# A change to a kernel

A Trainium2 kernel in raw Bass. Each change is traced through the code before it is run; then its result is given, and at the end why.

## The inputs

From the reference program:

~~~python
D_MODEL = 1024
BATCH = 1
SEQ = 512
DEPTH = 1
D_MIX = D_MODEL
D_POOL = D_MIX // 2
POOL_WINDOWS = (2, 4, 8, 16)
N_POOL_GROUPS = len(POOL_WINDOWS)
POOL_GROUP = D_POOL // N_POOL_GROUPS
D_SSM = D_MIX - D_POOL
SSM_GROUP = 16
N_SSM_GROUPS = D_SSM // SSM_GROUP
SSM_STATE = 64
N_DIR = 2
DT_MIN = 0.001
DT_MAX = 0.1
N_EXPERT_GROUPS = 4
EXPERTS_PER_GROUP = 8
TOP_K_IN_GROUP = 2
D_EXPERT = D_MODEL // 4
D_PLE = 256
RMS_EPS = 1e-6
kernel_name = 'hymba_pool_s5_hmoe_block'
F32 = jnp.float32
~~~

The reference program's inputs, by name, type and shape:

~~~text
x: float32 [1, 512, 1024]
p: float32 [1, 1, 512, 256]
g_mix: float32 [1, 1024]
w_in: float32 [1, 1024, 1024]
pool_w: float32 [1, 4, 128, 128]
pool_scale: float32 [1, 512]
ssm_a_re: float32 [1, 2, 32, 64]
ssm_a_im: float32 [1, 2, 32, 64]
ssm_log_dt: float32 [1, 2, 32]
ssm_b_re: float32 [1, 2, 32, 64, 16]
ssm_b_im: float32 [1, 2, 32, 64, 16]
ssm_c_re: float32 [1, 2, 32, 16, 64]
ssm_c_im: float32 [1, 2, 32, 16, 64]
ssm_d: float32 [1, 512]
glu_w: float32 [1, 512, 512]
glu_b: float32 [1, 512]
w_out: float32 [1, 1024, 1024]
g_ffn: float32 [1, 1024]
router_grp_w: float32 [1, 1024, 4]
router_grp_b: float32 [1, 4]
router_exp_w: float32 [1, 4, 1024, 8]
router_exp_b: float32 [1, 4, 8]
exp_w_gate: float32 [1, 4, 8, 1024, 256]
exp_w_up: float32 [1, 4, 8, 1024, 256]
exp_w_down: float32 [1, 4, 8, 256, 1024]
g_ple: float32 [1, 1024]
ple_gate_w: float32 [1, 1024, 1024]
ple_gate_b: float32 [1, 1024]
ple_proj_w: float32 [1, 256, 1024]
g_final: float32 [1024]
~~~

## The kernel

This version passes the check below. Parts that the changes do not touch are left out, as marked.

~~~python
from contextlib import ExitStack
import concourse.bass as bass
import numpy as np
from concourse import mybir
ALU = mybir.AluOpType
ACT = mybir.ActivationFunctionType
AX = mybir.AxisListType
F32 = mybir.dt.float32
I32 = mybir.dt.int32
P = 128
T = 512
DM = 1024
NT = T // P
KC = DM // P
DP = 512
WINDOWS = (2, 4, 8, 16)
PAD = 8
PW_ = T + 2 * PAD
G = 32
CH = 16
NS = 64
L = 8
NCH = T // L
GB = 8
NB = G // GB
NG = 4
NEG = 8
NE = NG * NEG
DE = 256
DPLE = 256
EPS = 1e-6
CAP = 64
ROUNDS = T // CAP
PIECE = 2048
NPIECE = 22
LOADS = 8
YBUF = 3
XBUF = 2
TWO_PI = 6.283185307179586
PI_LO = 3.1415925
# ... lines 41 to 43 left out
ROUND = 12582912.0
EMPTY = 2 * T
# ... lines 46 to 64 left out
C_ID, C_TRI, C_ONE, C_EDGE, C_NUM, C_LOW, C_PAIR, C_HALF, C_PLACE, C_END = (
    0, 128, 256, 384, 448, 480, 488, 496, 497, 625)
def at(t, parts, off, dims):
    p0, p1 = parts
    width = t.shape[1]
    return bass.AP(t, p0 * width + off, [[width, p1 - p0]] + [list(d) for d in dims])
def dr(a, off, dims):
    return bass.AP(a.tensor, off, [list(d) for d in dims])
def least(eng, sem, value):
    if isinstance(value, int) and value <= 0:
        return
    eng.wait_ge(sem, value)
class Chain:
    def __init__(self, eng, sem):
        self.eng, self.sem, self.n = eng, sem, 0
    def do(self, ins):
        ins.then_inc(self.sem, 1)
        self.n += 1
        return self.n
    def settle(self):
        self.eng.wait_ge(self.sem, self.n)
def build(nc, A, out):
    ctx = ExitStack()
    with ctx:
        def sb(name, width, dt=F32):
            return ctx.enter_context(nc.sbuf_tensor(name, [P, width], dt))
        def sem(name):
            return ctx.enter_context(nc.semaphore(name))
        def scratch(name, shape, dt=F32):
            return nc.dram_tensor(name, shape, dt, kind="Internal").ap()
        ALL = (0, P)
        FWD, BWD = (0, NS), (NS, P)
# ... lines 97 to 101 left out
        zbuf = sb("zbuf", NB * T + 4 * PW_)
        cst = sb("cst", C_END)
        rw = sb("rw", KC * (NG + NE))
        vec = sb("vec", 24 + 20)
# ... lines 106 to 118 left out
        bank = [ctx.enter_context(nc.psum_tensor(f"bank{k}", [P, 512], F32)) for k in range(8)]
        V_MIX, V_FFN, V_PLE, V_POOL, V_D, V_GLU = 0, 8, 36, 24, 28, 32
# ... lines 121 to 123 left out
        R_CW, R_CWN = 0, 4608
        R_U = 9216
        R_BB, R_BBI = R_U + 2048, R_U + 2048 + 528
        R_CL = R_BB + 1056
        R_W = R_CL + 1024
        R_T = R_W + 2048
        R_X = R_T + 4096
        R_CRAW = R_CW
        R_K = R_W
        R_PW = R_T
        R_PC = R_PW + 18 * G
        R_CS, R_CD = R_PC + 27 * G, R_PC + 27 * G + 512
        R_TMP = R_CD + 512
        R_GLU = R_T
        R_Y = R_U
        R_YC = R_X
        R_ZG = R_X + 2048
        R_LAM = R_X
        R_BRAW = R_X + 2560
        assert R_TMP + 1152 <= R_X and R_X + 65 * 64 <= 12 * PIECE
        B_KB, KB = 0, 48
        M_WT, M_XO, M_XN = 0, 0, 0
        M_PT, M_PW = 4096, 4096 + 2 * PW_
        M_XT, M_SG, M_HT, M_Y, M_XG = 0, 2048, 2304, 2560, 4096
        Z_SSM, Z_POOL = 0, NB * T
        Q = {}
# ... lines 150 to 168 left out
        ld_x = [sem(f"ld_x{t}") for t in range(NT)]
        ld_wout0, ld_wout1, ld_glu, ld_ppw, ld_wple, ld_fin = (
            sem(n) for n in ("ld_wout0", "ld_wout1", "ld_glu", "ld_ppw", "ld_wple", "ld_fin"))
        gu_ready = [sem(f"gu_ready{k}") for k in range(LOADS)]
        down_ready = [sem(f"down_ready{k}") for k in range(LOADS)]
        h_stored, h_back = sem("h_stored"), sem("h_back")
        dve_step, pool_step = sem("dve_step"), sem("pool_step")
        ss_done, rms_root, rstd_done, turned_ps, ut_done = (
            sem(n) for n in ("ss_done", "rms_root", "rstd_done", "turned_ps", "ut_done"))
        xn_done, vec_done = sem("xn_done"), sem("vec_done")
        c_ps, c_done, lam_dt, lam_arg, lam_exp, lam_red, lam_sin, lam_done, lam_ps = (
            sem(n) for n in ("c_ps", "c_done", "lam_dt", "lam_arg", "lam_exp", "lam_red", "lam_sin",
                             "lam_done", "lam_ps"))
        ld_gain, kb_done = sem("ld_gain"), sem("kb_done")
        pow_done, pin_done = sem("pow_done"), sem("pin_done")
        win_ps, zs_done, zs_stored = sem("win_ps"), sem("zs_done"), sem("zs_stored")
        u_ready = [sem(f"u_ready{m}") for m in range(NB)]
        w_built, wt_ps, wt_done, e_ps, e_done = (
            sem(n) for n in ("w_built", "wt_ps", "wt_done", "e_ps", "e_done"))
        cw_built, k_ps, k_done, k_stored, toep_ready, tu_done = (
            sem(n) for n in ("cw_built", "k_ps", "k_done", "k_stored", "toep_ready", "tu_done"))
        zp_ps, zp_done, diff_done, a_ps, a_done, wo0_ps, wo0_sb, wo0_done = (
            sem(n) for n in ("zp_ps", "zp_done", "diff_done", "a_ps", "a_done", "wo0_ps", "wo0_sb", "wo0_done"))
# ... lines 192 to 207 left out
        ld_pairs = [sem(f"ld_pairs{t}") for t in range(NT)]
        comb, ld_wple1, gate_ps, gate_in, gate_sb, gated, fin_done = (
            sem(n) for n in ("comb", "ld_wple1", "gate_ps", "gate_in", "gate_sb", "gated", "fin_done"))
        stored, half_root = sem("stored"), sem("half_root")
        ident = at(cst, ALL, C_ID, [[1, P]])
        ident32 = at(cst, (0, 32), C_ID, [[1, 32]])
        B_PIN, B_TMP, B_WT = 2, 3, 4
        E_BANK = (6, 6, 6, 4)
        PS_A2, PS_T1, PS_T2 = 0, 4 * G, 6 * G
        K_BANK = (2, 1, 6, 7, 4, 5)
        Y_BANK, A_BANK = (0, 1, 2, 4), (5, 6, 7)
        YT_BANK, G_BANK = (3, 0, 5, 1), (2, 4, 7, 6)
        XO_CUT = (0, 12, 24, 36, 48, 58, NCH)
        ZP_ORDER, M_ORDER = (3, 2, 1, 0), (0, 2, 1, 3)
        def y_split(b):
            return (at(ring, ALL, R_Y + b // 2 * 2 * T + b % 2 * 4 * CH, [[CH, 4], [P, L], [1, CH]]),
                    at(bank[Y_BANK[b]], ALL, 0, [[P, 4], [CH, L], [1, CH]]))
        PP_BANK = (0, 2, 6, 7)
        ROOT3 = tuple(NT + t + 1 for t in range(NT))
        ROOT4 = tuple(2 * NT + t + 1 for t in range(NT))
        def place(p):
            i = p % NPIECE
            return ((ring, i * PIECE) if i < 12 else (big, (i - 12) * PIECE) if i < 16 else
                    (zbuf, (i - 16) * PIECE) if i < 18 else (h, (i - 18) * PIECE) if i < 20 else (ut, (i - 20) * PIECE))
        E_RN, E_SG, E_O = 2 * PIECE, 4 * PIECE, 2 * PIECE
        E_PPW, E_PIN, E_PPT = 10 * PIECE, 11 * PIECE, 11 * PIECE + NT * DPLE
        E_WPLE = (8 * PIECE, 0)
        O_SLOT = 9 * PIECE
        M_GF, M_BP = 4096, 5120
# ... lines 237 to 242 left out
        def vcol(c):
            return at(vec, ALL, c, [[1, 1]])
        def lam(k):
            return at(ring, (0, G), R_LAM + k * P, [[1, P]])
        def most(eng):
            return eng.value_load(at(flag, (0, 1), 0, [[1, 1]]), min_val=0, max_val=T)
        def load_piece(eng, e, k, to, done):
            w = (wg_d, wu_d, wd_d)[k]
            eng.dma_start(at(to[0], ALL, to[1], [[1, PIECE]]),
                          w[e].rearrange("(p j) f -> p (j f)", p=P)).then_inc(done, 16)
        def weights(eng, p):
            e, k = p // 3, p % 3
            load_piece(eng, e, k, place(p), gu_ready[e % LOADS] if k < 2 else down_ready[e % LOADS])
        @block.sync
        def _(sp):
# ... lines 258 to 260 left out
            sp.dma_start(at(big, ALL, 0, [[DP, KC], [1, DP]]),
                         dr(A["w_in"], DP, [[KC * DM, P], [DM, KC], [1, DP]])).then_inc(ld_win0, 16)
            for n, name in enumerate(("ssm_b_re", "ssm_b_im")):
                for d in range(2):
# ... lines 265 to 272 left out
            for n, name in enumerate(("pool_scale", "ssm_d", "glu_b")):
                sp.dma_start(at(vrow, (4 * n, 4 * n + 4), 0, [[1, P]]),
                             dr(A[name], 0, [[P, 4], [1, P]])).then_inc(ld_vec, 16)
            sp.dma_start(at(vec, ALL, V_FFN, [[1, KC]]), dr(A["g_ffn"], 0, [[KC, P], [1, KC]])).then_inc(ld_vec, 16)
            sp.dma_start(at(vrow, (12, 20), 0, [[1, P]]), dr(A["g_ple"], 0, [[P, KC], [1, P]])).then_inc(ld_vec, 16)
            sp.dma_start(at(big, ALL, KC * DP, [[DP, KC], [1, DP]]),
                         dr(A["w_in"], 0, [[KC * DM, P], [DM, KC], [1, DP]])).then_inc(ld_win1, 16)
            sp.wait_ge(turned_ps, 1)
            sp.dma_start(at(moe, ALL, M_PW, [[P, 4], [1, P]]),
# ... lines 282 to 292 left out
            for m in range(NB):
                sp.wait_ge(zs_done, m + 1)
                for g in range(GB):
                    sp.dma_start(dr(z_d, (m * GB + g) * NCH, [[G * NCH, CH], [CH * G * NCH, L], [1, NCH]]),
# ... lines 297 to 299 left out
                sp.dma_start(at(ring, ALL, R_U + m * T, [[1, T]]),
                             dr(z_d, m * T, [[G * NCH, P], [1, T]])).then_inc(u_ready[m], 16)
            sp.wait_ge(k_ps, 6)
            sp.dma_start(at(big, ALL, 0, [[DM, 4], [1, DM]]),
# ... lines 304 to 314 left out
            for s in range(L):
                sp.dma_start(at(ring, (CH * s, CH * s + CH), R_T, [[P, G], [1, P]]),
                             dr(k_d, (L - 1 - s) * CH, [[15 * CH, CH], [CH * 15 * CH, G], [1, P]])
                             ).then_inc(toep_ready, 16)
            sp.wait_ge(zp_ps, NB)
            sp.dma_start(at(big, ALL, 4 * DM, [[DM, 4], [1, DM]]),
                         dr(A["w_out"], 4 * P * DM, [[DM, P], [P * DM, 4], [1, DM]])).then_inc(ld_wout1, 16)
            sp.wait_ge(tu_done, 1)
            sp.dma_start(at(ring, ALL, R_GLU, [[DP, 4], [1, DP]]),
                         dr(A["glu_w"], 0, [[DP, P], [P * DP, 4], [1, DP]])).then_inc(ld_glu, 16)
            sp.wait_ge(y_ps, NB)
            for p in range(4):
# ... lines 327 to 368 left out
            def load_gate(half, done):
                sp.dma_start(at(ring, ALL, E_WPLE[half], [[512, KC], [1, 512]]),
                             dr(A["ple_gate_w"], half * 512, [[DM, P], [P * DM, KC], [1, 512]])).then_inc(done, 16)
# ... lines 372 to 396 left out
        def _(act):
            def copy(o, i, signal):
                act.activation(o, i, ACT.Copy).then_inc(signal, 1)
            def mean_root(src, junk, ss, t, done):
                act.activation(junk, src, ACT.Square, accum_out=at(small, ALL, ss + t, [[1, 1]])).then_inc(done, 1)
            def warm(k, function=ACT.Sqrt):
                act.activation(at(small, ALL, S_WARM + k, [[1, 1]]), at(small, ALL, S_EPS, [[1, 1]]), function)
            def take(j, gain):
                act.activation(at(ut, ALL, j * T, [[1, T]]), bank[j][:, :], ACT.Copy, scale=vcol(gain + j)
                               ).then_inc(ut_done, 1)
            act.dma_start(at(vec, ALL, V_MIX, [[1, KC]]), dr(A["g_mix"], 0, [[KC, P], [1, KC]])).then_inc(ld_gain, 16)
            for n, name in enumerate(("ssm_a_re", "ssm_a_im")):
                act.dma_start(at(ring, (0, G), R_LAM + n * P, [[NS, 2], [1, NS]]),
                              dr(A[name], 0, [[NS, G], [G * NS, 2], [1, NS]])).then_inc(ld_small, 16)
            for d in range(2):
                act.dma_start(at(ring, (0, G), R_LAM + 2 * P + d, [[1, 1]]),
                              dr(A["ssm_log_dt"], d * G, [[1, G], [1, 1]])).then_inc(ld_small, 16)
            act.wait_ge(eps_set, 1)
            warm(0, ACT.Sqrt)
# ... lines 416 to 423 left out
                           ACT.Exp).then_inc(lam_dt, 1)
            act.wait_ge(lam_arg, 1)
            act.activation(lam(4), lam(3), ACT.Exp).then_inc(lam_exp, 1)
            warm(1, ACT.Sin)
            act.wait_ge(lam_red, 1)
            act.activation(lam(8), lam(7), ACT.Sin).then_inc(lam_sin, 1)
            act.activation(lam(9), lam(7), ACT.Sin, scale=0.5).then_inc(lam_sin, 1)
            act.wait_ge(turned_ps, 1)
            act.wait_ge(ld_gain, 16)
            for j in range(0, KC, 2):
                take(j, V_MIX)
            def zs_out(m):
                act.wait_ge(win_ps, m + 1)
                copy(at(zbuf, ALL, Z_SSM + m * T, [[1, NCH], [NCH, L]]),
                     at(bank[m % 2], ALL, 0, [[L, NCH], [1, L]]), zs_done)
            zs_out(0)
            act.wait_ge(pow_done, 1)
            for ri in range(2):
                pw = R_PW + ri * 9 * G
                copy(at(bank[B_PIN], FWD, ri * L * G, [[G, L], [1, G]]),
                     at(ring, FWD, pw + 7 * G, [[-G, L], [1, G]]), pin_done)
                copy(at(bank[B_PIN], BWD, ri * L * G, [[1, L * G]]), at(ring, BWD, pw, [[1, L * G]]), pin_done)
            act.wait_ge(c_ps, 1)
            act.activation(at(ring, ALL, R_CL, [[1, 512]]), bank[4][:, :], ACT.Copy).then_inc(c_done, 1)
            act.activation(at(ring, ALL, R_CL + 512, [[1, 512]]), bank[5][:, :], ACT.Copy, scale=-1.0
                           ).then_inc(c_done, 1)
            act.activation(at(vec, ALL, V_POOL, [[1, 20]]), bank[6][:, 0:20], ACT.Copy).then_inc(vec_done, 1)
            def wt_out(b, hb):
                act.wait_ge(wt_ps, 2 * b + hb + 1)
                if b >= 2:
                    act.wait_ge(e_ps, b - 1)
                for ri in range(2):
                    copy(at(moe, ALL, M_WT + (b % 2) * 2048 + ri * 1024 + hb * 512, [[1, 512]]),
                         bank[B_WT + ri][:, :], wt_done)
            def e_out(b):
                act.wait_ge(e_ps, b + 1)
                src = bank[E_BANK[b]]
                copy(at(ring, FWD, R_X + 64 + b * GB, [[1, GB], [64, NCH]]),
                     at(src, FWD, 0, [[NCH, GB], [1, NCH]]), e_done)
                copy(at(ring, BWD, R_X + 64 * NCH + b * GB, [[1, GB], [-64, NCH]]),
                     at(src, BWD, 0, [[NCH, GB], [1, NCH]]), e_done)
            def zp_out(i):
                act.wait_ge(zp_ps, i + 1)
                copy(at(zbuf, ALL, Z_POOL + ZP_ORDER[i] * PW_ + PAD, [[1, T]]), bank[i % 2][:, :], zp_done)
            def xo_out(c):
                a, b = XO_CUT[c:c + 2]
                act.wait_ge(scan_b, b - 2)
                copy(at(moe, FWD, M_XO + a, [[NCH, 2 * G], [1, b - a]]),
                     at(ring, FWD, R_X + 64 * a, [[1, 2 * G], [64, b - a]]), xo_fwd)
                if b < NCH:
                    copy(at(moe, BWD, M_XO + NCH - b, [[NCH, 2 * G], [1, b - a]]),
                         at(ring, BWD, R_X + 64 * (b - 1), [[1, 2 * G], [-64, b - a]]), xo_bwd)
            zs_out(1)
# ... lines 477 to 499 left out
            def a_out(i):
                m = ZP_ORDER[i]
                act.wait_ge(a_ps, i + 1)
                act.activation(at(ut, ALL, m * T, [[1, T]]), bank[A_BANK[i % 3]][:, :], ACT.Copy, scale=vcol(V_POOL + m)
                               ).then_inc(a_done, 1)
# ... lines 505 to 510 left out
            def wo0_out(n):
                act.wait_ge(wo0_ps, n + 1)
                least(act, wo0_done, n - 1)
                copy(at(moe, ALL, M_PT + (n % 2) * 512, [[1, 512]]), bank[A_BANK[n % 3]][:, :], wo0_sb)
# ... lines 515 to 553 left out
            def silu(e):
                act.wait_ge(gu_ps, e + 1)
                least(act, hg_sb, 2 * e)
                act.activation(at(moe, (0, CAP), M_SG, [[1, DE]]), at(bank[1 + e % 2], (0, CAP), 0, [[1, DE]]),
                               ACT.Silu).then_inc(sg_sb, 1)
            def y_out(e):
                act.wait_ge(dn_ps, e + 1)
                least(act, ys_stored[e % YBUF], e // YBUF * 16)
                copy(at(moe, ALL, M_Y + e % YBUF * 512, [[1, 512]]), bank[4 + e % 2][:, :], dn_sb)
# ... lines 563 to 587 left out
            def root(ss, rs, junk, t, count):
                mean_root(at(h, ALL, t * DM, [[1, DM]]), at(ring, ALL, junk + t * DM, [[1, DM]]), ss, t, ss_done)
                act.wait_ge(ss_done, NT + count)
                act.activation(at(small, ALL, rs + t, [[1, 1]]), at(small, ALL, ss + t, [[1, 1]]), ACT.Sqrt,
                               bias=at(small, ALL, S_EPS, [[1, 1]]), scale=1.0 / DM).then_inc(rms_root, 1)
            def sigmoid(n):
                act.wait_ge(gate_in, n + 1)
                sg = at(ring, ALL, E_SG + n * 512, [[1, 512]])
                act.activation(sg, sg, ACT.Sigmoid).then_inc(gate_sb, 1)
            def norm3(t):
                act.wait_ge(comb, 4 * (t + 1))
                root(S_SS3, S_RS3, E_RN, t, ROOT3[t])
            def norm4(t):
                act.wait_ge(gated, 2 * (t + 1))
                root(S_SS4, S_RS4, E_SG, t, ROOT4[t])
            def square_half(n, col):
                act.wait_ge(gated, n + 1)
                act.activation(at(ring, ALL, E_SG + n * 512, [[1, 512]]), at(h, ALL, n * 512, [[1, 512]]), ACT.Square,
                               accum_out=at(small, ALL, col, [[1, 1]])).then_inc(ss_done, 1)
            for t in range(NT - 1):
                norm3(t)
# ... lines 609 to 625 left out
        def _(dve):
            own = Chain(dve, dve_step)
            def tt(o, a, b, op):
                return dve.tensor_tensor(o, a, b, op)
            def seq(ins):
                own.do(ins)
                own.settle()
            def inverse(col, n, count):
                dve.wait_ge(rms_root, count)
                o = at(small, ALL, col, [[1, n]])
                dve.reciprocal(o, o).then_inc(rstd_done, 1)
                dve.wait_ge(rstd_done, count)
            def normalise(dst, base, t, col):
                return dve.tensor_scalar(at(dst, ALL, base + t * DM, [[1, P], [P, KC]]),
                                         at(h, ALL, t * DM, [[KC, P], [1, KC]]),
                                         at(small, ALL, col + t, [[1, 1]]), None, ALU.mult)
            dve.memset(at(small, ALL, S_EPS, [[1, 1]]), EPS).then_inc(eps_set, 1)
            for t in range(NT):
                inverse(S_RS + t, 1, t + 1)
                normalise(moe, M_XN, t, S_RS).then_inc(xn_done, 1)
            gdn = [[NS, 2], [1, NS]]
            are, aim, dt = lam(0), lam(1), at(ring, (0, G), R_LAM + 2 * P + 2, [[1, 2], [0, NS]])
            def lam3(k):
                return at(ring, (0, G), R_LAM + k * P, gdn)
            dve.wait_ge(lam_dt, 1)
            tt(lam3(3), lam3(0), dt, ALU.mult).then_inc(lam_arg, 1)
            seq(tt(lam3(5), lam3(1), dt, ALU.mult))
            seq(dve.tensor_scalar(lam(6), lam(5), 1.0 / TWO_PI, ROUND, ALU.mult, ALU.add))
            seq(dve.tensor_scalar(lam(6), lam(6), ROUND, None, ALU.subtract))
            seq(dve.scalar_tensor_tensor(lam(5), lam(6), -TP1, lam(5), ALU.mult, ALU.add))
            seq(dve.scalar_tensor_tensor(lam(5), lam(6), -TP2, lam(5), ALU.mult, ALU.add))
            seq(dve.scalar_tensor_tensor(lam(5), lam(6), -TP3, lam(5), ALU.mult, ALU.add))
            dve.tensor_scalar(lam(7), lam(5), PI_LO, -PI_LO, ALU.min, ALU.max).then_inc(lam_red, 1)
            dve.wait_ge(turned_ps, 1)
            dve.wait_ge(ld_gain, 16)
            for j in range(1, KC, 2):
                dve.tensor_scalar(at(ut, ALL, j * T, [[1, T]]), bank[j][:, :], vcol(V_MIX + j), None, ALU.mult
                                  ).then_inc(ut_done, 1)
            seq(tt(lam(10), are, are, ALU.mult))
            seq(tt(lam(11), aim, aim, ALU.mult))
            seq(tt(lam(10), lam(10), lam(11), ALU.add))
            seq(dve.reciprocal(lam(10), lam(10)))
            dve.wait_ge(lam_sin, 2)
            seq(tt(lam(9), lam(9), lam(9), ALU.mult))
            seq(dve.tensor_scalar(lam(9), lam(9), -2.0, 1.0, ALU.mult, ALU.add))
# ... lines 671 to 682 left out
            def grid(off, dims):
                return at(ring, ALL, off, dims)
# ... lines 685 to 726 left out
            def e_out(b):
                dve.wait_ge(e_ps, b + 1)
                src = bank[E_BANK[b] + 1]
                dve.tensor_copy(at(ring, FWD, R_X + 64 + G + b * GB, [[1, GB], [64, NCH]]),
                                at(src, FWD, 0, [[NCH, GB], [1, NCH]])).then_inc(e_done, 1)
                dve.tensor_copy(at(ring, BWD, R_X + 64 * NCH + G + b * GB, [[1, GB], [-64, NCH]]),
                                at(src, BWD, 0, [[NCH, GB], [1, NCH]])).then_inc(e_done, 1)
            dve.wait_ge(pin_done, 4)
            for b in range(NB):
# ... lines 736 to 760 left out
            seq(dve.tensor_copy(at(bank[B_TMP], ALL, PS_A2, [[1, 4 * G]]), at(small, ALL, S_A2, [[1, 4 * G]])))
            dve.wait_ge(win_ps, NB)
            kb = [[KB * G, 2], [KB, G], [1, CH]]
            bb = [[R_BBI - R_BB, 2], [CH, G], [1, CH]]
# ... lines 765 to 778 left out
            def scan_step(n):
                prev, new = R_X + n * 64 + 64, R_X + n * 64 + 128
                tt(t1, a_re2, grid(prev, [[G, 2], [1, G]]), ALU.mult).then_inc(scan_a, 1)
                tt(t2, a_im2, grid(prev, [[G, 2], [1, G]]), ALU.mult).then_inc(scan_a, 1)
                dve.wait_ge(scan_a, n * 3 + 1)
                tt(grid(new, [[1, 2 * G]]), grid(new, [[1, 2 * G]]), at(lanes, ALL, PS_T1, [[1, 2 * G]]),
                   ALU.add).then_inc(scan_a, 1)
                dve.wait_ge(scan_a, n * 3 + 3)
                tt(grid(new, [[G, 2], [1, G]]), grid(new, [[G, 2], [1, G]]),
                   at(lanes, ALL, PS_T2 + G, [[-G, 2], [1, G]]), ALU.add).then_inc(scan_b, 1)
                dve.wait_ge(scan_b, n + 1)
# ... lines 790 to 801 left out
            for m in range(NB):
                dve.wait_ge(gate_done, m + 1)
                tt(at(ut, ALL, (4 + m) * T, [[1, L], [L, NCH]]), at(ring, ALL, R_ZG + m * T, [[NCH, L], [1, NCH]]),
                   at(ring, ALL, R_YC + m * T, [[NCH, L], [1, NCH]]), ALU.mult).then_inc(cat_done, 1)
            def residual(t):
                for n in (2 * t, 2 * t + 1):
                    dve.wait_ge(wo1_ps, n + 1)
                    hv = at(h, ALL, n * 512, [[1, 512]])
                    tt(hv, bank[n][:, :], hv, ALU.add).then_inc(h_done, 1)
            def norm(t):
                inverse(S_RS2 + t, 1, NT + 1 + t)
                normalise(zbuf, 0, t, S_RS2).then_inc(v_done, 1)
            def turned(t, count, gain, signal):
                dve.wait_ge(turned_ps, count)
                for n in range(2):
                    tt(at(ut, ALL, 4 * n * T + t * P, [[T, 4], [1, P]]), at(bank[2 * t + n], ALL, 0, [[P, 4], [1, P]]),
                       at(vec, ALL, gain + 4 * n, [[1, 4], [0, P]]), ALU.mult).then_inc(signal, 1)
            def logits(t):
                dve.wait_ge(log_ps, t + 1)
                tt_l = at(logit, ALL, t * 36, [[1, 36]])
                dve.tensor_copy(tt_l, bank[2 * t][:, 0:36]).then_inc(logit_sb, 1)
# ... lines 823 to 838 left out
            def qv(name, dims, off=0):
                return at(ut, ALL, Q[name] + off, dims)
            def cv(off, dims):
                return at(cst, ALL, off, dims)
            def peak(o, i, op=ALU.max):
                seq(dve.tensor_reduce(o, i, AX.X, op))
# ... lines 845 to 858 left out
            def first_best(src, best, a, b, hot):
                peak(qv(best, one), qv(src, eight))
                seq(tt(qv(a, eight), qv(src, eight), qv(best, [[1, NT], [0, NEG]]), ALU.is_equal))
                seq(tt(qv(a, eight), qv(a, eight), cv(C_LOW, [[0, NT], [1, NEG]]), ALU.mult))
                peak(qv(b, one), qv(a, eight))
                seq(tt(qv(hot, eight), qv(a, eight), qv(b, [[1, NT], [0, NEG]]), ALU.is_equal))
# ... lines 865 to 898 left out
            def tokens(o, table, done):
                dve.tensor_scalar(o, table, 1, None, ALU.logical_shift_right).then_inc(done, 1)
            def half_rows(o, table, done):
                dve.tensor_scalar(o, table, 2.0, cv(C_HALF, [[1, 1]]), ALU.mult, ALU.add).then_inc(done, 1)
# ... lines 903 to 907 left out
            def x_out(k, signal):
                for n in range(2):
                    tt(at(moe, ALL, M_XT + k * DM + n * 512, [[P, 4], [1, P]]), at(bank[n * 6], ALL, 0, [[P, 4], [1, P]]),
                       at(vec, ALL, V_FFN + 4 * n, [[1, 4], [0, P]]), ALU.mult).then_inc(signal, 1)
            def hidden(src, signal):
                for j in range(2):
                    tt(at(vrow, (j * CAP, j * CAP + CAP), 0, [[1, P]]), at(moe, (0, CAP), M_SG + j, [[2, P]]),
                       at(src, (CAP, P), j, [[2, P]]), ALU.mult).then_inc(signal, 1)
            def x_step(q):
                dve.wait_ge(xT_ps, q + 1)
                least(dve, gu_ps, 2 * q - 2)
                x_out(q % 2, xT_sb)
            def step(e):
                dve.wait_ge(sg_sb, e + 1)
                least(dve, hT_ps, e)
                hidden(bank[1 + e % 2], hg_sb)
                dve.wait_ge(hT_ps, e + 1)
                least(dve, dn_ps, e - 1)
                dve.tensor_copy(at(moe, ALL, M_HT + (e % 2) * P, [[1, P]]), bank[3][:, 0:P]).then_inc(hT_sb, 1)
                if e % 2 == 0 and e + 2 < NE:
                    x_step(e // 2 + 1)
# ... lines 929 to 968 left out
            def combine(t):
                dve.wait_ge(ld_pairs[t], 16)
                if t == 0:
                    dve.wait_ge(h_back, 16)
                for n in range(2):
                    hv = at(h, ALL, t * DM + n * 512, [[1, 512]])
                    for k, col in enumerate((S_W1, S_W2)):
                        dve.scalar_tensor_tensor(hv, at(big, ALL, t * 2 * DM + k * DM + n * 512, [[1, 512]]),
                                                 at(small, ALL, col + t, [[1, 1]]), hv, ALU.mult, ALU.add
                                                 ).then_inc(comb, 1)
                        if k == 0:
                            dve.wait_ge(comb, 4 * t + 2 * n + 1)
            def turned_g_ple(t):
                for n in range(2):
                    dve.wait_ge(turned_ps, 1 + NT + 2 * t + n + 1)
                    tt(at(ut, ALL, 4 * n * T + t * P, [[T, 4], [1, P]]), at(bank[2 * t + n], ALL, 0, [[P, 4], [1, P]]),
                       at(vec, ALL, V_PLE + 4 * n, [[1, 4], [0, P]]), ALU.mult).then_inc(ut_done, 1)
            def gate(n):
                dve.wait_ge(gate_ps, n + 1)
                dve.scalar_tensor_tensor(at(ring, ALL, E_SG + n * 512, [[1, 512]]), bank[n][:, :],
                                         at(small, ALL, S_RS3 + n // 2, [[1, 1]]), at(moe, ALL, M_BP + n % 2 * 512, [[1, 512]]),
                                         ALU.mult, ALU.add).then_inc(gate_in, 1)
            def gated_sum(n):
                sg, hv = at(ring, ALL, E_SG + n * 512, [[1, 512]]), at(h, ALL, n * 512, [[1, 512]])
                dve.wait_ge(gate_sb, n + 1)
                seq(tt(sg, sg, at(zbuf, ALL, n * 512, [[1, 512]]), ALU.mult))
                tt(hv, hv, sg, ALU.add).then_inc(gated, 1)
            def scaled(t, col, width):
                return dve.scalar_tensor_tensor(at(ring, ALL, E_O + t * DM + col, [[1, width]]),
                                                at(h, ALL, t * DM + col, [[1, width]]), at(small, ALL, S_RS4 + t, [[1, 1]]),
                                                at(moe, ALL, M_GF + col, [[1, width]]), ALU.mult, ALU.mult)
            def final(t):
                inverse(S_RS4 + t, 1, NT + ROOT4[t])
                scaled(t, 0, DM).then_inc(fin_done, 1)
# ... lines 1003 to 1031 left out
        def _(pool):
            own = Chain(pool, pool_step)
            def seq(ins):
                own.do(ins)
                own.settle()
# ... lines 1037 to 1043 left out
            def grid(off, dims):
                return at(ring, ALL, off, dims)
            pool.wait_ge(c_done, 2)
            cl, cn = grid(R_CL, [[1, 512]]), grid(R_CL + 512, [[1, 512]])
            own.do(pool.tensor_tensor(grid(R_CS, [[1, 512]]), cn, cl, ALU.add))
# ... lines 1049 to 1074 left out
            for step, i in enumerate(ZP_ORDER):
                w = WINDOWS[i]
                pool.wait_ge(zp_done, step + 1)
                z = Z_POOL + i * PW_
                src, base, n, k = zbuf, z, 1, 0
# ... lines 1080 to 1115 left out
            pairs = pairs_d
            def rows_in(k, index, done):
                pool.indirect_dma_start(at(moe, ALL, M_XG + k * DM, [[1, DM]]), None, v_d,
                                        bass.IndirectOffsetOnAxis(ap=index, axis=0),
                                        bounds_check=T - 1, oob_is_err=False).then_inc(done, 16)
            def rows_out(k, index, done):
                pool.indirect_dma_start(pairs, bass.IndirectOffsetOnAxis(ap=index, axis=0),
                                        at(moe, ALL, M_Y + k * 512, [[1, 512]]), None,
                                        bounds_check=4 * T - 1, oob_is_err=False).then_inc(done, 16)
            def gather(q):
                least(pool, xT_ps, q - XBUF + 1)
                least(pool, xg_ready[q % XBUF], q // XBUF * 16)
                rows_in(q % XBUF, gidx_all[:, q:q + 1], xg_ready[q % XBUF])
            def scatter(e):
                pool.wait_ge(dn_sb, e + 1)
                least(pool, ys_stored[e % YBUF], e // YBUF * 16)
                rows_out(e % YBUF, sidx_all[:, e:e + 1], ys_stored[e % YBUF])
# ... lines 1133 to 1138 left out
            for k in range(YBUF):
                pool.wait_ge(ys_stored[k], 16 * len(range(k, NE, YBUF)))
            def note(k):
                return pool.tensor_tensor(at(fill, (0, 1), 4 + k, [[1, 1]]), at(fill, (0, 1), 0, [[1, 1]]),
                                          at(fill, (0, 1), 1, [[1, 1]]), ALU.add)
# ... lines 1144 to 1175 left out
                seq(pool.tensor_tensor(sg, sg, at(zbuf, ALL, n * 512, [[1, 512]]), ALU.mult))
                pool.tensor_tensor(hv, hv, sg, ALU.add).then_inc(gated, 1)
        @block.tensor
        def _(pe):
            def mm(o, a, b, start, stop, loose=False):
                return pe.matmul(o, a, b, start=start, stop=stop, skip_group_check=loose)
            def rv(off, n, parts=ALL):
                return at(ring, parts, off, [[1, n]])
            def win(m, dst, col, between=None):
                order = (1, 3, 5, 7, 0, 2, 4, 6)
                for j in order:
                    if between and j == order[4]:
                        between()
                    last = mm(bank[dst][:, :], at(big, ALL, col + j * DP + m * P, [[1, P]]),
                              at(ut, ALL, j * T, [[1, T]]), j == order[0], j == order[-1])
                return last
            pe.wait_ge(ld_c, 16)
            for t in range(NT):
                pe.wait_ge(xn_done, t + 1)
                for j in range(KC):
                    last = pe.transpose(bank[j][:, t * P:(t + 1) * P], at(moe, ALL, M_XN + t * DM + j * P, [[1, P]]),
                                        ident)
            last.then_inc(turned_ps, 1)
            pe.wait_ge(ut_done, KC)
            pe.wait_ge(ld_win0, 16)
            def lam_turned():
                pe.wait_ge(lam_done, 1)
                for k, src in enumerate((12, 13, 14, 15)):
                    last = pe.transpose(bank[7][:, k * G:(k + 1) * G], lam(src), ident32)
                last.then_inc(lam_ps, 1)
            win(0, 0, 0, lam_turned).then_inc(win_ps, 1)
            pe.wait_ge(ld_craw, 64)
            pe.wait_ge(ld_vec, 80)
            for ri in range(2):
                for m in range(NB):
                    pe.transpose(bank[4 + ri][:, m * P:(m + 1) * P], rv(R_CRAW + ri * 512 + m * P, P), ident)
            pe.transpose(bank[6][:, 0:20], at(vrow, (0, 20), 0, [[1, P]]), at(cst, (0, 20), C_ID, [[1, 20]])
                         ).then_inc(c_ps, 1)
            def z_ssm(m, between=None):
                least(pe, zs_done, m - 1)
                win(m, m % 2, 0, between).then_inc(win_ps, 1)
            def z_pool(i, between=None):
                pe.wait_ge(ld_win1, 16)
                if i < 2:
                    pe.wait_ge(zs_done, i + 3)
                else:
                    pe.wait_ge(zp_done, i - 1)
                if i == 3:
                    pe.wait_ge(k_done, 2)
                win(ZP_ORDER[i], i % 2, KC * DP, between).then_inc(zp_ps, 1)
            def end_states(b):
                pe.wait_ge(wt_done, 4 * (b + 1))
                pe.wait_ge(u_ready[b], 16)
                least(pe, e_done, min(4 * b, 8))
                if b == 3:
                    pe.wait_ge(wt_done, 4 * NB)
                for ri in range(2):
                    for g in range(GB):
                        last = mm(bank[E_BANK[b] + ri][:, g * NCH:(g + 1) * NCH],
                                  at(moe, ALL, M_WT + (b % 2) * 2048 + ri * 1024 + g * P, [[1, P]]),
                                  rv(R_U + (b * GB + g) * NCH, NCH), True, True)
                last.then_inc(e_ps, 1)
            def w_rows(b, hb):
                pe.wait_ge(w_built, 2 * b + hb + 1)
                least(pe, wt_done, 2 * (2 * b + hb))
                for ri in range(2):
                    for g in range(4 * hb, 4 * hb + 4):
                        last = pe.transpose(bank[B_WT + ri][:, (g % 4) * P:(g % 4 + 1) * P],
                                            rv(R_W + ri * 1024 + g * P, P), ident)
                last.then_inc(wt_ps, 1)
            z_ssm(1)
            pe.wait_ge(c_done, 2)
            pe.wait_ge(vec_done, 1)
            z_ssm(2, lambda: w_rows(0, 0))
            w_rows(0, 1)
            z_ssm(3, lambda: w_rows(1, 0))
            w_rows(1, 1)
            end_states(0)
            w_rows(2, 0)
            z_pool(0, lambda: w_rows(2, 1))
            end_states(1)
            w_rows(3, 0)
# ... lines 1258 to 1263 left out
            pe.wait_ge(kb_done, 1)
            pe.wait_ge(zp_done, 2)
            for pos in range(16):
                dst, col = bank[K_BANK[pos // 3]], pos % 3 * 9 * CH
# ... lines 1268 to 1276 left out
            def pool_out(i):
                m = ZP_ORDER[i]
                pe.wait_ge(diff_done, i + 1)
                least(pe, a_done, i - 2)
                mm(bank[A_BANK[i % 3]][:, :], at(moe, ALL, M_PW + m * P, [[1, P]]),
                   at(zbuf, ALL, Z_POOL + m * PW_ + PAD, [[1, T]]), True, True).then_inc(a_ps, 1)
            def wout(n, dst, chunks):
                t, half = n // 2, n % 2
                for c in chunks:
                    if n == 0 and c >= 4:
                        pe.wait_ge(cat_done, c - 3)
                    last = mm(bank[dst][:, :], at(ut, ALL, c * T + t * P, [[1, P]]),
                              at(big, ALL, c * DM + half * 512, [[1, 512]]), c == chunks[0], c == chunks[-1])
                return last
            def wout0(n):
                least(pe, wo0_sb, n - 2)
                wout(n, A_BANK[n % 3], range(4)).then_inc(wo0_ps, 1)
# ... lines 1294 to 1301 left out
            pe.wait_ge(toep_ready, 16 * L)
            pe.wait_ge(zp_done, 4)
            def chunk_rows(b, hh):
                return bank[Y_BANK[b]][hh * NS:(hh + 1) * NS, :]
# ... lines 1306 to 1312 left out
            def y_rows(b):
                for k in range(4):
                    for ri, c_off in enumerate((R_CW, R_CWN)):
                        for hh in range(2):
                            g = 16 * hh + 4 * b + k
                            last = mm(chunk_rows(b, hh)[:, k * P:(k + 1) * P],
                                      at(moe, ALL, M_XO + ri * 2048 + g * NCH, [[1, NCH]]),
                                      rv(c_off + g * 9 * CH + CH, P), False, k == 3 and ri == 1, True)
                last.then_inc(y_ps, 1)
            def y_turned(m):
                hh, half = m // 2, m % 2
                pe.wait_ge(y_even, half + 1)
                pe.wait_ge(y_odd, half + 1)
                parts = (hh * NS, (hh + 1) * NS)
                for s in range(L):
                    last = pe.transpose(bank[YT_BANK[m]][:, s * NCH:(s + 1) * NCH],
                                        at(ring, parts, R_Y + half * 2 * T + s * P, [[1, P]]),
                                        at(cst, parts, C_ID + hh * NS, [[1, NS]]))
                last.then_inc(yt_ps, 1)
            pe.wait_ge(xo_fwd, len(XO_CUT) - 1)
            pe.wait_ge(xo_bwd, len(XO_CUT) - 1)
            for b in range(NB):
                y_rows(b)
# ... lines 1336 to 1349 left out
                last.then_inc(glu_ps, 1)
            pe.wait_ge(ld_wout1, 16)
            def turned(src, base, ready, t):
                pe.wait_ge(ready, t + 1)
                for j in range(KC):
                    last = pe.transpose(bank[2 * t + j // 4][:, (j % 4) * P:(j % 4 + 1) * P],
                                        at(src, ALL, base + t * DM + j * P, [[1, P]]), ident)
                last.then_inc(turned_ps, 1)
            def logits(t):
                pe.wait_ge(ut_done, KC + 2 * (t + 1))
                dst = bank[2 * t][:, 0:36]
                for j in range(KC):
                    mm(dst, at(ut, ALL, j * T + t * P, [[1, P]]), at(rw, ALL, j * 36, [[1, 36]]), j == 0, False)
                mm(dst, at(cst, (0, 1), C_ONE, [[1, P]]), at(rbias, (0, 1), 0, [[1, 36]]), False, True
                   ).then_inc(log_ps, 1)
            for t in range(NT):
                if t == NT - 1:
                    turned(zbuf, 0, v_done, 0)
                for n in (2 * t, 2 * t + 1):
# ... lines 1369 to 1373 left out
            def rank():
                pe.wait_ge(mask_done, 1)
                mm(bank[7][:, 0:NT * NE], at(cst, ALL, C_TRI, [[1, P]]), at(ut, ALL, Q["MS"], [[1, NT * NE]]),
                   True, False, True)
                mm(bank[7][:, 0:(NT + 1) * NE], at(cst, ALL, C_ONE, [[1, P]]),
                   at(ut, ALL, Q["px"], [[1, (NT + 1) * NE]]), False, True, True).then_inc(rank_ps, 1)
            def table():
                pe.wait_ge(place_done, 1)
                for n in range(2 * NT):
                    last = mm(bank[6][:, 0:NE], at(ut, ALL, Q["oh"] + n * P, [[1, P]]),
                              at(ut, ALL, Q["rh"] + n * NE, [[1, NE]]), n == 0, n == 2 * NT - 1)
                last.then_inc(tbl_ps, 1)
            pe.wait_ge(logit_sb, NT)
            def proj(n):
                t, half = n // 2, n % 2
                least(pe, pp_done, n - 3)
                for j in range(2):
                    last = mm(bank[PP_BANK[n % 4]][:, :], rv(E_PPT + j * T + t * P, P),
                              rv(E_PPW + j * DM + half * 512, 512), j == 0, j == 1)
                last.then_inc(pp_ps, 1)
            rank()
            table()
            def x_rows(k):
                for j in range(KC):
                    last = pe.transpose(bank[j // 4 * 6][:, (j % 4) * P:(j % 4 + 1) * P],
                                        at(moe, ALL, M_XG + k * DM + j * P, [[1, P]]), ident)
                return last
            def gate_up(k, odd, gate_w, up_w, dst):
                for j in range(KC):
                    for n, w in enumerate((gate_w, up_w)):
                        last = mm(bank[dst][n * CAP:(n + 1) * CAP, 0:DE],
                                  at(moe, ALL, M_XT + k * DM + j * P + odd * CAP, [[1, CAP]]),
                                  at(w[0], ALL, w[1] + j * DE, [[1, DE]]), j == 0, j == KC - 1)
                return last
            def h_rows():
                return pe.transpose(bank[3][:, 0:P], vrow[:, :], ident)
            def down(k, w, dst):
                for j in range(2):
                    for n in range(2):
                        last = mm(bank[dst][n * CAP:(n + 1) * CAP, :], at(moe, ALL, M_HT + k * P + j * CAP, [[1, CAP]]),
                                  at(w[0], ALL, w[1] + j * DM + n * 512, [[1, 512]]), j == 0, j == 1)
                return last
            def x_step(q):
                pe.wait_ge(xg_ready[q % XBUF], (q // XBUF + 1) * 16)
                least(pe, xT_sb, 2 * q)
                x_rows(q % XBUF).then_inc(xT_ps, 1)
            def gu_step(e):
                pe.wait_ge(xT_sb, e // 2 * 2 + 2)
                pe.wait_ge(gu_ready[e % LOADS], (e // LOADS + 1) * 32)
                least(pe, hg_sb, 2 * (e - 1))
                gate_up(e // 2 % 2, e % 2, place(3 * e), place(3 * e + 1), 1 + e % 2).then_inc(gu_ps, 1)
            def h_step(e):
                pe.wait_ge(hg_sb, 2 * e + 2)
                least(pe, hT_sb, e)
                h_rows().then_inc(hT_ps, 1)
            def down_step(e):
                pe.wait_ge(hT_sb, e + 1)
                pe.wait_ge(down_ready[e % LOADS], (e // LOADS + 1) * 16)
                least(pe, dn_sb, e - 1)
                down(e % 2, place(3 * e + 2), 4 + e % 2).then_inc(dn_ps, 1)
# ... lines 1434 to 1473 left out
            def gate(n):
                t, half = n // 2, n % 2
                for j in range(KC):
                    last = mm(bank[n][:, :], at(ut, ALL, j * T + t * P, [[1, P]]), rv(E_WPLE[half] + j * 512, 512),
                              j == 0, j == KC - 1)
                last.then_inc(gate_ps, 1)
            def turned_h(t):
                for n in range(2):
                    pe.wait_ge(comb, 4 * t + 2 * n + 2)
                    for j in range(4 * n, 4 * n + 4):
                        last = pe.transpose(bank[2 * t + n][:, (j % 4) * P:(j % 4 + 1) * P],
                                            at(h, ALL, t * DM + j * P, [[1, P]]), ident)
                    last.then_inc(turned_ps, 1)
            turned_h(0)
            pe.wait_ge(ld_wple, 16)
            for t in range(NT):
                pe.wait_ge(ut_done, KC + 2 * NT + 2 * (t + 1))
                gate(2 * t)
                if t + 1 < NT:
                    turned_h(t + 1)
                pe.wait_ge(ld_wple1, 16)
                gate(2 * t + 1)
_INS = ["x", "p", "g_mix", "w_in", "pool_w", "pool_scale", "ssm_a_re", "ssm_a_im", "ssm_log_dt", "ssm_b_re",
        "ssm_b_im", "ssm_c_re", "ssm_c_im", "ssm_d", "glu_w", "glu_b", "w_out", "g_ffn", "router_grp_w",
        "router_grp_b", "router_exp_w", "router_exp_b", "exp_w_gate", "exp_w_up", "exp_w_down", "g_ple",
        "ple_gate_w", "ple_gate_b", "ple_proj_w", "g_final"]
def kernel(**inputs):
# ... lines 1501 to 1506 left out
    for name, value in given.items():
        a = np.ascontiguousarray(value)
        arrays[f"in_{name}_dram"] = a
        aps[name] = nc.dram_tensor(f"in_{name}_dram", a.shape, mybir.dt.from_np(a.dtype), kind="ExternalInput").ap()
    out = nc.dram_tensor("out_0_dram", (1, T, DM), F32, kind="ExternalOutput").ap()
# ... lines 1512 to 1515 left out
~~~

## The check

Each version is built for the chip and then run in the instruction-level simulator with its race detector on. The run must end, and the outputs must be finite and agree with the reference within bounds. A version can fail by a data race, a semaphore race, a deadlock, NaN or inf, wrong values, a read of memory that it has not written, or a refusal by the build. The simulator fills memory that was never written with NaN and refuses most reads of bytes that still belong to an earlier tile.

## Change 1, to the kernel above

~~~diff
--- before.py
+++ after.py
@@ -175,7 +175,7 @@
         dve_step, pool_step = sem("dve_step"), sem("pool_step")
         ss_done, rms_root, rstd_done, turned_ps, ut_done = (
             sem(n) for n in ("ss_done", "rms_root", "rstd_done", "turned_ps", "ut_done"))
-        xn_done, vec_done = sem("xn_done"), sem("vec_done")
+        xn_done, ux_done = sem("xn_done"), sem("ux_done")
         c_ps, c_done, lam_dt, lam_arg, lam_exp, lam_red, lam_sin, lam_done, lam_ps = (
             sem(n) for n in ("c_ps", "c_done", "lam_dt", "lam_arg", "lam_exp", "lam_red", "lam_sin",
                              "lam_done", "lam_ps"))
@@ -214,7 +214,9 @@
         B_PIN, B_TMP, B_WT = 2, 3, 4
         E_BANK = (6, 6, 6, 4)
         PS_A2, PS_T1, PS_T2 = 0, 4 * G, 6 * G
-        K_BANK = (2, 1, 6, 7, 4, 5)
+        K_BANK = (2, 0, 6, 7, 4, 5)
+        X_DVE, X_ACT = (1, 3), (0, 2, 4, 5, 6, 7)
+        UT0 = len(X_DVE)
         Y_BANK, A_BANK = (0, 1, 2, 4), (5, 6, 7)
         YT_BANK, G_BANK = (3, 0, 5, 1), (2, 4, 7, 6)
         XO_CUT = (0, 12, 24, 36, 48, 58, NCH)
@@ -403,7 +405,7 @@
                 act.activation(at(small, ALL, S_WARM + k, [[1, 1]]), at(small, ALL, S_EPS, [[1, 1]]), function)
             def take(j, gain):
                 act.activation(at(ut, ALL, j * T, [[1, T]]), bank[j][:, :], ACT.Copy, scale=vcol(gain + j)
-                               ).then_inc(ut_done, 1)
+                               ).then_inc(ux_done, 1)
             act.dma_start(at(vec, ALL, V_MIX, [[1, KC]]), dr(A["g_mix"], 0, [[KC, P], [1, KC]])).then_inc(ld_gain, 16)
             for n, name in enumerate(("ssm_a_re", "ssm_a_im")):
                 act.dma_start(at(ring, (0, G), R_LAM + n * P, [[NS, 2], [1, NS]]),
@@ -430,12 +432,12 @@
             act.activation(lam(9), lam(7), ACT.Sin, scale=0.5).then_inc(lam_sin, 1)
             act.wait_ge(turned_ps, 1)
             act.wait_ge(ld_gain, 16)
-            for j in range(0, KC, 2):
+            for j in X_ACT:
                 take(j, V_MIX)
             def zs_out(m):
                 act.wait_ge(win_ps, m + 1)
                 copy(at(zbuf, ALL, Z_SSM + m * T, [[1, NCH], [NCH, L]]),
-                     at(bank[m % 2], ALL, 0, [[L, NCH], [1, L]]), zs_done)
+                     at(bank[(m + 1) % 2], ALL, 0, [[L, NCH], [1, L]]), zs_done)
             zs_out(0)
             act.wait_ge(pow_done, 1)
             for ri in range(2):
@@ -447,7 +449,7 @@
             act.activation(at(ring, ALL, R_CL, [[1, 512]]), bank[4][:, :], ACT.Copy).then_inc(c_done, 1)
             act.activation(at(ring, ALL, R_CL + 512, [[1, 512]]), bank[5][:, :], ACT.Copy, scale=-1.0
                            ).then_inc(c_done, 1)
-            act.activation(at(vec, ALL, V_POOL, [[1, 20]]), bank[6][:, 0:20], ACT.Copy).then_inc(vec_done, 1)
+            act.activation(at(vec, ALL, V_POOL, [[1, 20]]), bank[6][:, 0:20], ACT.Copy).then_inc(c_done, 1)
             def wt_out(b, hb):
                 act.wait_ge(wt_ps, 2 * b + hb + 1)
                 if b >= 2:
@@ -464,7 +466,7 @@
                      at(src, BWD, 0, [[NCH, GB], [1, NCH]]), e_done)
             def zp_out(i):
                 act.wait_ge(zp_ps, i + 1)
-                copy(at(zbuf, ALL, Z_POOL + ZP_ORDER[i] * PW_ + PAD, [[1, T]]), bank[i % 2][:, :], zp_done)
+                copy(at(zbuf, ALL, Z_POOL + ZP_ORDER[i] * PW_ + PAD, [[1, T]]), bank[(i + 1) % 2][:, :], zp_done)
             def xo_out(c):
                 a, b = XO_CUT[c:c + 2]
                 act.wait_ge(scan_b, b - 2)
@@ -658,7 +660,7 @@
             dve.tensor_scalar(lam(7), lam(5), PI_LO, -PI_LO, ALU.min, ALU.max).then_inc(lam_red, 1)
             dve.wait_ge(turned_ps, 1)
             dve.wait_ge(ld_gain, 16)
-            for j in range(1, KC, 2):
+            for j in X_DVE:
                 dve.tensor_scalar(at(ut, ALL, j * T, [[1, T]]), bank[j][:, :], vcol(V_MIX + j), None, ALU.mult
                                   ).then_inc(ut_done, 1)
             seq(tt(lam(10), are, are, ALU.mult))
@@ -1182,8 +1184,12 @@
             def rv(off, n, parts=ALL):
                 return at(ring, parts, off, [[1, n]])
             def win(m, dst, col, between=None):
-                order = (1, 3, 5, 7, 0, 2, 4, 6)
+                order = (1, 0, 3, 2, 4, 5, 6, 7)
                 for j in order:
+                    if m == 0 and col == 0 and j in X_DVE:
+                        pe.wait_ge(ut_done, X_DVE.index(j) + 1)
+                    if m == 0 and col == 0 and j in X_ACT:
+                        pe.wait_ge(ux_done, X_ACT.index(j) + 1)
                     if between and j == order[4]:
                         between()
                     last = mm(bank[dst][:, :], at(big, ALL, col + j * DP + m * P, [[1, P]]),
@@ -1196,14 +1202,13 @@
                     last = pe.transpose(bank[j][:, t * P:(t + 1) * P], at(moe, ALL, M_XN + t * DM + j * P, [[1, P]]),
                                         ident)
             last.then_inc(turned_ps, 1)
-            pe.wait_ge(ut_done, KC)
             pe.wait_ge(ld_win0, 16)
             def lam_turned():
                 pe.wait_ge(lam_done, 1)
                 for k, src in enumerate((12, 13, 14, 15)):
                     last = pe.transpose(bank[7][:, k * G:(k + 1) * G], lam(src), ident32)
                 last.then_inc(lam_ps, 1)
-            win(0, 0, 0, lam_turned).then_inc(win_ps, 1)
+            win(0, 1, 0, lam_turned).then_inc(win_ps, 1)
             pe.wait_ge(ld_craw, 64)
             pe.wait_ge(ld_vec, 80)
             for ri in range(2):
@@ -1213,7 +1218,7 @@
                          ).then_inc(c_ps, 1)
             def z_ssm(m, between=None):
                 least(pe, zs_done, m - 1)
-                win(m, m % 2, 0, between).then_inc(win_ps, 1)
+                win(m, (m + 1) % 2, 0, between).then_inc(win_ps, 1)
             def z_pool(i, between=None):
                 pe.wait_ge(ld_win1, 16)
                 if i < 2:
@@ -1222,7 +1227,7 @@
                     pe.wait_ge(zp_done, i - 1)
                 if i == 3:
                     pe.wait_ge(k_done, 2)
-                win(ZP_ORDER[i], i % 2, KC * DP, between).then_inc(zp_ps, 1)
+                win(ZP_ORDER[i], (i + 1) % 2, KC * DP, between).then_inc(zp_ps, 1)
             def end_states(b):
                 pe.wait_ge(wt_done, 4 * (b + 1))
                 pe.wait_ge(u_ready[b], 16)
@@ -1244,8 +1249,7 @@
                                             rv(R_W + ri * 1024 + g * P, P), ident)
                 last.then_inc(wt_ps, 1)
             z_ssm(1)
-            pe.wait_ge(c_done, 2)
-            pe.wait_ge(vec_done, 1)
+            pe.wait_ge(c_done, 3)
             z_ssm(2, lambda: w_rows(0, 0))
             w_rows(0, 1)
             z_ssm(3, lambda: w_rows(1, 0))
@@ -1356,7 +1360,7 @@
                                         at(src, ALL, base + t * DM + j * P, [[1, P]]), ident)
                 last.then_inc(turned_ps, 1)
             def logits(t):
-                pe.wait_ge(ut_done, KC + 2 * (t + 1))
+                pe.wait_ge(ut_done, UT0 + 2 * (t + 1))
                 dst = bank[2 * t][:, 0:36]
                 for j in range(KC):
                     mm(dst, at(ut, ALL, j * T + t * P, [[1, P]]), at(rw, ALL, j * 36, [[1, 36]]), j == 0, False)
@@ -1487,7 +1491,7 @@
             turned_h(0)
             pe.wait_ge(ld_wple, 16)
             for t in range(NT):
-                pe.wait_ge(ut_done, KC + 2 * NT + 2 * (t + 1))
+                pe.wait_ge(ut_done, UT0 + 2 * NT + 2 * (t + 1))
                 gate(2 * t)
                 if t + 1 < NT:
                     turned_h(t + 1)
~~~

### Trace

1. The hunks in order.
- Semaphores: `vec_done` becomes `ux_done`.
- Constants: `K_BANK[1]` goes from 1 to 0. `X_DVE = (1, 3)`, `X_ACT = (0, 2, 4, 5, 6, 7)` and `UT0 = 2` are new.
- ACT `take`: now increments `ux_done`, and its loop runs over `X_ACT`.
- ACT `zs_out` and `zp_out`: they read bank `(m + 1) % 2` and `(i + 1) % 2`.
- ACT vec copy from bank 6: now increments `c_done`.
- DVE takes: the loop runs over `X_DVE` and increments `ut_done`.
- PE `win`: a new `order`, with per-j waits for `m == 0 and col == 0`.
- PE top level: `ut_done >= KC` is removed, and `win(0, 1, 0, lam_turned)` targets bank 1.
- PE `z_ssm` and `z_pool`: the bank parity is flipped.
- PE: the `c_done >= 2` and `vec_done >= 1` waits become `c_done >= 3`.
- PE `logits` and the final gate loop: the base KC becomes UT0.

2. Coverage of ut. ACT takes j = 0, 2, 4, 5, 6, 7 and DVE takes j = 1, 3, so all eight 512-wide chunks are written once. The printed consumer is `win`, in order 1, 0, 3, 2, 4, 5, 6, 7. Its waits are: j=1, `ut_done` 1; j=0, `ux_done` 1; j=3, `ut_done` 2; j=2, `ux_done` 2; j=4, 3; j=5, 4; j=6, 5; j=7, 6. Each index matches its place in its tuple. ACT and DVE queues are strict FIFO per the Trainium skill (TensorE page), so count n means the first n takes are done. The accumulation flags start at `order[0]` = 1 and stop at `order[-1]` = 7, one each. The ut data is covered.

3. Is bank 1 free when `win(0, 1, ...)` first writes it? Bank 1 holds the turned x for j=1, read by DVE's first take. The first matmul has j=1 and stands behind `ut_done >= 1`, the increment of exactly that take. Until j=7 the accumulation stays in bank 1, which ACT does not touch. Covered.

4. Are the other banks that PE writes inside this `win` free? `between()` runs at `j == order[4]`, which is j=4. The statements before it in that trip are `pe.wait_ge(ux_done, X_ACT.index(j) + 1)`, with index 2, so `ux_done >= 3`. Earlier trips waited for `ut_done` 2 and `ux_done` 2. What is proved at this point is that banks 1, 3, 0, 2 and 4 have been read. `lam_turned` then does `pe.wait_ge(lam_done, 1)` and transposes four tables into `bank[7][:, k * G:(k + 1) * G]`, columns 0 to 127.

5. Bank 7 is the source of `take(7, V_MIX)`, which reads `bank[7][:, :]`, all 512 columns, as the sixth ACT take. Only `ux_done >= 6` shows that read finished, and PE waits for that at j=7, three trips after the transposes. The old line `pe.wait_ge(ut_done, KC)` covered bank 7 before any `win` began, and that line is gone.

6. Could `lam_done` supply the order? It needs an incrementer that follows take(7). On ACT the printed lines run from the Sin pair through the takes, `zs_out(0)`, `pow_done` and `pin_done`, and none increments `lam_done`. ACT's omitted lines 416 to 423 come before `lam_dt`, hence before the takes. DVE computes the lam rows; it waits for `lam_sin >= 2`, which ACT signals before take(0). DVE lines 671 to 682 are left out, but a wait there could learn of take(7) only through something ACT signals after it. Those signals are `ux_done`, a new name absent from the unprinted lines since the diff adds it nowhere there, and `zs_done` with everything that ACT signals behind `zs_out(0)`, all of which needs `win_ps >= 1`, raised only when this same `win` ends. A wait on the latter would deadlock with `lam_done`. So `lam_done` does not order take(7) against the transposes.

7. What does the overlap mean in the memory? PE writes bank 7 at columns 0 to 127 over 128 partitions while ACT may be reading, or not yet have read, the same bytes. The Trainium skill's PSUM page names a TensorE write with a ScalarE read in one bank and quadrant as a collision that the hardware does not arbitrate. With a late take(7) ut chunk 7 would also hold lam values. DVE's small lam chain may usually be slower than three more ACT takes, yet duration is no semaphore edge. This is an unordered pair of accesses.

8. The remaining bank parity. z_ssm(1) writes bank 0 after win(0) has waited for `ux_done` 6, so take(0) is past. z_ssm(2) writes bank 1 after `zs_done` 1; z_ssm(3) writes bank 0 after `zs_done` 2. z_pool(0) takes bank 1 with `zs_done` 3, whose last reader is zs_out(2) on bank 1. z_pool(1) takes bank 0 with `zs_done` 4. z_pool(2) takes bank 1 with `zp_done` 1; z_pool(3) takes bank 0 with `zp_done` 2 and `k_done` 2, and `K_BANK[1]` moved to 0 alongside it. The parity is consistent in the printed lines.

9. The c transposes write banks 4, 5 and 6 after win(0), which holds `ux_done >= 6`, so those takes are finished. `c_done` receives three increments in ACT order; the pool's `c_done >= 2` still means both CL copies, and PE's 3 adds vec. `z_pool` with m=0 has `col = 4096`, so the special waits stay off.

10. `ut_done` now starts at 2. Each DVE `turned` adds two, so logits(0) waits for 4 and logits(3) for 10. The last loop waits from 12 to 18, with four times two more increments from `turned_g_ple`. These counts are reachable and meet the same events as before.

11. Weighing: parity, counts and ut chunks close. The bank 7 write behind only `ux_done >= 3` stays open and no other edge reaches it. No printed wait forms a cycle, so a race report comes before any value comparison. The forecast is a data race on PSUM bank 7 between `lam_turned` and take(7).

Verdict before the run: it fails with a data race (chance of passing: 8 in 100).

### Result

The version failed with a data race.

~~~text
PsumBankConflict: PSUM bank conflict (core 0): PE WRITE(bank7) and the earlier Activation READ(bank7) both use PSUM bank 7, partitions 0-31, and nothing orders them: the earlier instruction is Activation instruction #25 and engine PE is only synchronized with Activation instructions through #22.
Prior Instruction I-437 : ACT Activation out=[dt.float32@ut_set+3584:[[4096, 128], [1, 512]]] in=[dt.float32@bank7_set:[[512, 128], [1, 512]], 0, dt.float32@vec_set+7:[[44, 128], [1, 1]], 0] func=ActivationFunctionType.Copy  update:S[ux_done]++1
Current Instruction I-2744 :  PE Matmult wait:S[lam_done]>=1 out=[dt.float32@bank7_set:[[512, 128], [1, 32]]] in=[dt.float32@cst_set:[[625, 32], [1, 32]], dt.float32@ring_set+21024:[[24576, 32], [1, 128]]] start_tensor_calc=True stop_tensor_calc=True is_transpose=True tile_size=(32, 128) tile_position=(0, 0) 
~~~

## Trying a fix

Step 5 found this: Activation #25 is `take(7, V_MIX)` reading bank 7, while PE, synchronized only through #22 (`take(4, V_MIX)`, `ux_done` 3), transposes into it. `lam_turned` needs all six takes counted first; waiting there keeps the early start on bank 1.

~~~diff
--- before.py
+++ after.py
@@ -1205,4 +1205,5 @@
             pe.wait_ge(ld_win0, 16)
             def lam_turned():
+                pe.wait_ge(ux_done, len(X_ACT))
                 pe.wait_ge(lam_done, 1)
                 for k, src in enumerate((12, 13, 14, 15)):
~~~

The sixth `ux_done` increment belongs to `take(7, V_MIX)`, so every transpose into bank 7 now follows its read. No cycle arises: the takes need `turned_ps` and `ld_gain`, both raised without `win(0, 1, ...)`. The three later waits become redundant. What remains is a fault hidden behind the first one, in left-out users of the swapped banks or of `ut_done`; the printed parity and counts agree, so a pass is likely. Chance of passing: 88 in 100.

The patched version passed the check.

The run confirms that the race is gone and that the printed and left-out users of the swapped banks and counts pass; the patched version was not run on a chip. The wait cures the fault, and 6 is the smallest count that covers `take(7, V_MIX)`. It gives up the overlap of the matmuls for j=4 to 6 with the takes after them. Calling `between()` in the last trip of `win`, behind the wait for `ux_done >= 6`, would order the same pair and keep that overlap; that was not run.

## Why change 1 failed

Accesses of two engines to one PSUM bank and quadrant must be ordered, as the message and the Trainium skill's PSUM page both have it. Before the change, `pe.wait_ge(ut_done, KC)` put all eight takes ahead of any `win`. That page measures a TensorE write with a ScalarE read as a collision error, with mostly wrong data read. A run on a chip is harmed when the two overlap, and also when the transposes land before the read, since ut chunk 7 then takes lam values; how often either happens was not measured.

The trace in hindsight. The forecast before the change's run was right, and by the true cause. Steps 4 and 5 decided it. Step 6 rested partly on left-out DVE lines 671 to 682; the message settles that doubt, since no edge reaches the sixth take.

To carry over. When one wait for all readers of a set of PSUM banks is split into waits per bank, check each other writer placed between those waits, such as a callback inside the loop, against the count reached at that point and the bank it writes.
